# A change to a kernel

A Trainium2 kernel in raw Bass. Each change is traced through the code before it is run; then its result is given, and at the end why.

## The inputs

From the reference program:

~~~python
D_MODEL = 2048
BATCH = 1
SEQ = 256
DEPTH = 1
POOL_WINDOWS = (2, 4, 8, 16)
POOL_GROUPS = 4
POOL_WIDTH = D_MODEL // 2
POOL_GROUP_DIM = POOL_WIDTH // POOL_GROUPS
GLA_HEADS = 4
GLA_KEY_DIM = D_MODEL // 2
GLA_VALUE_DIM = D_MODEL
GLA_HEAD_K = GLA_KEY_DIM // GLA_HEADS
GLA_HEAD_V = GLA_VALUE_DIM // GLA_HEADS
GLA_GATE_RANK = 16
GLA_GATE_TAU = 16.0
GLA_CHUNK = 64
D_FF = -(-8 * D_MODEL // (3 * 256)) * 256
N_BRANCHES = 2
EPS = 1e-6
IN_SIZES = (POOL_WIDTH, GLA_KEY_DIM, GLA_KEY_DIM, GLA_VALUE_DIM, GLA_GATE_RANK, GLA_VALUE_DIM, N_BRANCHES * D_MODEL)
D_IN = sum(IN_SIZES)
DEPTH_2 = 2
MEM_TOKENS = 256
ROPE_THETA = 10000.0
Q_BLOCK = 128
MLA_HEADS = D_MODEL // 256
QK_NOPE_DIM = 128
QK_ROPE_DIM = 64
QK_HEAD_DIM = QK_NOPE_DIM + QK_ROPE_DIM
V_HEAD_DIM = 128
Q_LORA_RANK = D_MODEL // 4
KV_LORA_RANK = D_MODEL // 8
MLA_WIDTH = MLA_HEADS * V_HEAD_DIM
CONV_WIDTH = D_MODEL // 4
CONV_K = 3
MEM_HEADS = 4
MEM_HEAD_DIM = D_MODEL // 16
def setup_inputs(seed=0):
    out = dict(first_inputs(seed))
    for name, value in second_inputs(seed + 1).items():
        if name != "x":
            out[name + "_2"] = value
    return out
def setup_inputs(seed=0):
    import zlib
    import numpy as np
    out = dict(_drawn_inputs(seed))
    spreads = {}
    factors = {'b_branch_gates': 8.0,
     'q_norm_g_2': 8.0,
     'kv_norm_g_2': 8.0,
     'mem_norm_g_2': 8.0,
     'post_norm_g_2': 3.627}
    for name, (base, spread) in spreads.items():
        noise = np.random.default_rng([zlib.crc32(name.encode()), seed]).standard_normal(out[name].shape)
        drawn = base * np.exp(spread * noise) if base else spread * noise
        out[name] = __import__('jax').numpy.asarray(drawn.astype(out[name].dtype))
    for name, factor in factors.items():
        out[name] = (out[name] * factor).astype(out[name].dtype)
    return out
~~~

## The kernel

This version passes the check below. Parts that the changes do not touch are left out, as marked.

~~~python
from contextlib import ExitStack
import numpy as np
import concourse.bass as bass
from concourse import mybir
F32 = mybir.dt.float32
F32R = mybir.dt.float32r
I32 = mybir.dt.int32
ACT = mybir.ActivationFunctionType
ALU = mybir.AluOpType
AX = mybir.AxisListType
T = 256
DM = 2048
KD = DM // 128
DFF = 5632
EPS = 1e-6
NRAW, NSPLIT, AHEAD = 6, 4, 3
LEVELS = (64, 32, 16, 8, 4, 2, 1)
TWO_PI = 6.283185307179586
C_ID, C_M, C_MASK, C_INV = 0, 128, 128 + 1536, 128 + 1536 + 448
C_END = C_INV + 32
GAINS = {}
_at = 0
# ... lines 23 to 26 left out
G_END = _at
# ... lines 28 to 52 left out
class Queues:
    def __init__(self, nc, ctx):
        self.nc, self.ctx = nc, ctx
        self.engines = {"sync": nc.sync, "gpsimd": nc.gpsimd, "scalar": nc.scalar, "vector": nc.vector,
                        "tensor": nc.tensor}
        self.sems, self.count = {}, {}
        self.waited = {e: {} for e in self.engines}
    def sem(self, name):
        if name not in self.sems:
            self.sems[name] = self.ctx.enter_context(self.nc.semaphore(name))
            self.count[name] = 0
        return self.sems[name]
# ... lines 65 to 77 left out
    def pe(self, fn, *waits, stage="pe_bg"):
        return self.put("tensor", stage, fn, waits)
    def dve(self, fn, *waits, stage="dve_bg"):
        return self.put("vector", stage, fn, waits)
    def act(self, fn, *waits, stage="act_bg"):
        return self.put("scalar", stage, fn, waits)
    def pool(self, fn, *waits, stage="pool"):
        return self.put("gpsimd", stage, fn, waits)
    def dma(self, stage, out, in_, *waits):
        return self.put("sync", stage, lambda e: e.dma_start(out, in_), waits, by=16)
class Halves:
    def __init__(self, h, l):
        self.h, self.l, self.ready, self.read = h, l, {}, None
class Group:
    def __init__(self, act, cols, kts, per, fin, gain=None):
        self.act, self.cols, self.kts, self.per, self.fin, self.gain = act, cols, kts, per, fin, gain
        self.n = sum(w for _, w in cols)
        self.renews = ()
def turns(n):
    for _ in range(n):
        yield
def build(nc, a, cst, cpool, gains, out):
    with ExitStack() as ctx:
        q = Queues(nc, ctx)
        base = 1152
        def at(name, shape, off, dt=F32):
            return nc.alloc_sbuf_tensor_at(name, shape, dt, offset=base + int(off * 1024))
        ident = at("ident", [128, 128], 0)
        gain = at("gain", [128, G_END], 0.5)
        st = at("st", [128, 256], 1.5)
        junk = at("junk", [128, 512], 2.5)
        cM = at("cM", [128, 1536], 208.5, F32R)
        cM0 = at("cM0", [128, 1536], 188)
        cMask = at("cMask", [128, 448], 4.5)
        raw = [at(f"raw{i}", [128, 1024], 12 + 4 * i) for i in range(NRAW)]
        wh = [at(f"wh{i}", [128, 1024], 36 + 4 * i, F32R) for i in range(NSPLIT)]
        wl = [at(f"wl{i}", [128, 1024], 52 + 4 * i, F32R) for i in range(NSPLIT)]
        RA, RB, RC = 68, 100, 132
        def halves(name, nk, off_h, off_l):
            return Halves(at(name + "h", [128, nk, T], off_h, F32R), at(name + "l", [128, nk, T], off_l, F32R))
        pm = [ctx.enter_context(nc.psum_tensor(f"pm{i}", [128, 2, 512], F32)) for i in range(2)]
        pb = {i: ctx.enter_context(nc.psum_tensor(f"pb{i}", [128, 512], F32)) for i in (4, 5, 6, 7)}
        pm_free = [(), ()]
        bank_free = {4: (), 5: (), 6: (), 7: ()}
        busy = set()
        done = {}
        def acquire(*banks):
            for b in banks:
                if b not in busy:
                    busy.add(b)
                    return b
            return None
        def release(b, *tokens):
            bank_free[b] = tokens
            busy.discard(b)
        cols = [0]
        def stat(n):
            cols[0] += n
            return st[:, cols[0] - n:cols[0]]
        gens = []
        def spawn(g):
            gens.append(g)
        def pump():
            for g in list(gens):
                try:
                    next(g)
                except StopIteration:
                    gens.remove(g)
        def until(cond):
            n = 0
            while not cond():
                assert gens and n < 20000, "nothing left to wait for"
                pump()
                n += 1
        def gcol(name, i):
            o = GAINS[name][0] + i
            return gain[:, o:o + 1]
        t_c = [q.dma("d_c0", ident[:, :], cst[:, C_ID:C_ID + 128])]
        def split(ps_view, dst, kt0, n, gname, gi, toks):
            if gname is None:
                h = q.act(lambda e: e.activation(dst.h[:, kt0:kt0 + n, :], ps_view, ACT.Copy), *toks, stage="act_h")
                l = q.dve(lambda e: e.tensor_tensor(dst.l[:, kt0:kt0 + n, :], ps_view,
                                                    dst.h[:, kt0:kt0 + n, :].bitcast(F32), ALU.subtract),
                          h, stage="dve_l")
                for j in range(n):
                    dst.ready[kt0 + j] = l
                return l
            hs = []
            for j in range(n):
                hs.append(q.act(lambda e, j=j: e.activation(dst.h[:, kt0 + j, :], ps_view[:, j, :], ACT.Copy,
                                                      scale=gcol(gname, gi + j)), *toks, t_gain, stage="act_h"))
            for j in range(n):
                l = q.dve(lambda e, j=j: e.scalar_tensor_tensor(
                    dst.l[:, kt0 + j, :], ps_view[:, j, :], gcol(gname, gi + j),
                    dst.h[:, kt0 + j, :].bitcast(F32), ALU.mult, ALU.subtract), hs[-1], t_gain, stage="dve_l")
                dst.ready[kt0 + j] = l
            return l
        def transposes(src, toks, nft, dst, kt0, gname=None, gi=0, free=(), after=None, lead=2):
            pending = None
            yield from turns(lead)
            def evacuate(p):
                b, i, n, t = p
                view = pb[b][:, 0:n * T].rearrange("p (n t) -> p n t", t=T)
                l = split(view, dst, kt0 + i, n, gname, gi + i, (t, *free))
                release(b, l)
            for i in range(0, nft, 2):
                n = min(2, nft - i)
                while (b := acquire(6, 7)) is None:
                    if pending:
                        evacuate(pending)
                        pending = None
                    yield
                def run(e, i=i, n=n, b=b):
                    for j in range(n):
                        for half in range(2):
                            o = j * T + half * 128
                            ins = e.transpose(pb[b][:, o:o + 128], src(i + j, half), ident[:, :])
                    return ins
                t = q.pe(run, t_c[0], *bank_free[b], *toks(i), *(toks(i + 1) if n == 2 else ()), stage="pe_t")
                if pending:
                    evacuate(pending)
                pending = (b, i, n, t)
                if after is not None:
                    after(t)
                yield
            evacuate(pending)
        def copy_transposed(src, toks, nft, dst, put, free=(), after=None):
            yield from turns(2)
            for i in range(0, nft, 2):
                n = min(2, nft - i)
                while (b := acquire(6, 7)) is None:
                    yield
                def run(e, i=i, n=n, b=b):
                    for j in range(n):
                        for half in range(2):
                            o = j * T + half * 128
                            ins = e.transpose(pb[b][:, o:o + 128], src(i + j, half), ident[:, :])
                    return ins
                t = q.pe(run, t_c[0], *bank_free[b], *toks, stage="pe_t")
                yield
                view = pb[b][:, 0:n * T].rearrange("p (n t) -> p n t", t=T)
                c = q.act(lambda e, i=i, n=n, view=view: e.activation(dst(i, n), view, ACT.Copy), t, *free)
                release(b, c)
                for j in range(n):
                    put(i + j, c, t)
                yield
        def rstd(parts, n, toks, into):
            width = parts[1]
            s = parts[0]
            if n > 1:
                r = stat(2)
                t = q.dve(lambda e: e.tensor_reduce(r, s.rearrange("p (h c) -> p h c", h=2), AX.X, ALU.add), *toks)
                s2, toks = r, (t,)
            else:
                s2 = s
            v = stat(2)
            t = q.dve(lambda e: e.tensor_scalar(v, s2, 1.0 / width, EPS, ALU.mult, ALU.add), *toks)
            return q.pool(lambda e: e.tensor_tensor(into, v, neg_half, ALU.pow), t, t_nh)
        junk_t = [None]
        def squares(src, ssout, *toks):
            n = 1
            for d in src.shape[1:]:
                n *= d
            junk_t[0] = q.act(lambda e: e.activation(junk[:, 0:n], src, ACT.Square, accum_out=ssout),
                              *toks, junk_t[0])
            return junk_t[0]
        slabs, split_done, raw_count = [], [], [0]
        pe_done = []
        loads = {}
        def load(j):
            g, kts = slabs[j]
            r = raw[j % NRAW][:, 0:len(kts) * g.n].rearrange("p (k n) -> p k n", n=g.n)
            free = split_done[j - NRAW] if j >= NRAW else None
            o = 0
            for ap, w in g.cols:
                loads[j] = q.dma(f"d_w{j % NRAW}", r[:, :, o:o + w],
                                 ap[kts[0] * 128:(kts[-1] + 1) * 128, :].rearrange("(k p) n -> p k n", p=128), free)
                o += w
        def emit_split(j):
            g, kts = slabs[j]
            n = len(kts) * g.n
            r, h, l = raw[j % NRAW], wh[j % NSPLIT], wl[j % NSPLIT]
            free = pe_done[j - NSPLIT] if j >= NSPLIT else None
            if g.gain is None:
                th = q.act(lambda e: e.activation(h[:, 0:n], r[:, 0:n], ACT.Copy), loads[j], free, stage="act_w")
                tl = q.dve(lambda e: e.tensor_tensor(l[:, 0:n], r[:, 0:n], h[:, 0:n].bitcast(F32), ALU.subtract),
                           th, stage="dve_w")
            else:
                for i, k in enumerate(kts):
                    s = slice(i * g.n, (i + 1) * g.n)
                    th = q.act(lambda e, s=s, k=k: e.activation(h[:, s], r[:, s], ACT.Copy, scale=gcol(g.gain, k)),
                               loads[j], free, t_gain, stage="act_w")
                for i, k in enumerate(kts):
                    s = slice(i * g.n, (i + 1) * g.n)
                    tl = q.dve(lambda e, s=s, k=k: e.scalar_tensor_tensor(
                        l[:, s], r[:, s], gcol(g.gain, k), h[:, s].bitcast(F32), ALU.mult, ALU.subtract),
                        th, t_gain, stage="dve_w")
            split_done.append(tl)
            if j + NRAW < len(slabs):
                load(j + NRAW)
        def stream(groups):
            for g in groups:
                for i in range(0, len(g.kts), g.per):
                    slabs.append((g, g.kts[i:i + g.per]))
            for j in range(NRAW):
                load(j)
                if j < 3:
                    load_x(j + 1)
            for f in late_loads:
                spawn(f())
            pump()
            pump()
            n, pair = 0, 0
            for g in groups:
                until(lambda: pm_free[pair] is not None)
                acc, free = pm[pair], pm_free[pair]
                pm_free[pair] = None
                first, last = g.kts[0], g.kts[-1]
                for i in range(0, len(g.kts), g.per):
                    kts = g.kts[i:i + g.per]
                    while len(split_done) <= min(n + AHEAD, len(slabs) - 1):
                        emit_split(len(split_done))
                    h, l = wh[n % NSPLIT], wl[n % NSPLIT]
                    for m, k in enumerate(kts):
                        until(lambda: k in g.act.ready)
                        def run(e, k=k, m=m, h=h, l=l):
                            s = slice(m * g.n, (m + 1) * g.n)
                            for half in range(2):
                                t = slice(half * 128, half * 128 + 128)
                                o = acc[:, half, 0:g.n]
                                e.matmul(o, g.act.h[:, k, t], h[:, s], start=(k == first), stop=False)
                                e.matmul(o, g.act.h[:, k, t], l[:, s], start=False, stop=False)
                                ins = e.matmul(o, g.act.l[:, k, t], h[:, s], start=False, stop=(k == last))
                            return ins
                        tok = q.pe(run, split_done[n], g.act.ready[k], *free, stage="pe_w")
                        free = ()
                        pump()
                    pe_done.append(tok)
                    n += 1
                g.act.read = tok
                for act in g.renews:
                    act.ready.clear()
                def finish(g=g, acc=acc, tok=tok, pair=pair):
                    def free_now(*toks):
                        pm_free[pair] = toks
                    yield from g.fin(acc, tok, free_now)
                f = finish()
                if next(f, done) is not done:
                    spawn(f)
                pair = 1 - pair
            while gens:
                pump()
        late_loads = []
        x_in = a["x"].rearrange("b (h p) d -> p (b h) d", p=128)
        X0 = at("x0", [128, 2, DM], RC)
        t_x = []
        def load_x(c):
            t_x.append(q.dma(f"d_xc{c}", X0[:, :, c * 512:(c + 1) * 512], x_in[:, :, c * 512:(c + 1) * 512]))
        load_x(0)
        t_gain = q.dma("d_g", gain[:, :], gains)
        neg_half = stat(2)
        t_nh = q.pool(lambda e: e.memset(neg_half, -0.5))
        hT = halves("hT", 16, RA, RA + 16)
        rs1 = stat(2)
        ss1 = stat(8)
        def start():
            toks = []
            g = transposes(lambda ft, half: X0[:, half, ft * 128:(ft + 1) * 128], lambda ft: (t_x[ft // 4],), 16, hT, 0,
                           "mix_pre", lead=0, after=lambda t: done.update(x0T=t))
            for i, _ in enumerate(g):
                if i < 8:
                    half, c = i // 4, i % 4
                    toks.append(squares(X0[:, half, c * 512:(c + 1) * 512], ss1[:, half * 4 + c:half * 4 + c + 1], t_x[c]))
                yield
            done["x0sq"] = toks[-1]
            done["rs1"] = rstd((ss1, DM), 4, toks, rs1)
        spawn(start())
        w_in = a["w_in"][0]
        o_p, o_q, o_k, o_v, o_g, o_r, o_gl = 0, 1024, 2048, 3072, 5120, 5136, 7184
        p_tm = at("p_tm", [128, 2, 1024], RB)
        dT = at("dT", [128, 8, T], RB + 16)
        poolM = at("poolM", [128, 2, 4, T], RC + 16)
        wpool = at("wpool", [128, 8, T], RC + 24)
        paT = halves("paT", 8, RC + 32, RC + 40)
        def fin_p(c):
            def fin(acc, tok, free_now):
                yield
                while "rs1" not in done:
                    yield
                for half in range(2):
                    t = q.act(lambda e, half=half: e.activation(
                        p_tm[:, half, c * 512:(c + 1) * 512], acc[:, half, :], ACT.Copy, scale=rs1[:, half:half + 1]),
                        tok, done["rs1"])
                free_now(t)
                yield from turns(2)
                for i in range(2):
                    ft0 = 4 * c + 2 * i
                    while (b := acquire(4, 5)) is None:
                        yield
                    def run(e, ft0=ft0, b=b):
                        for j in range(2):
                            for h in range(2):
                                ins = e.matmul(pb[b][:, j * T:(j + 1) * T], p_tm[:, h, (ft0 + j) * 128:(ft0 + j + 1) * 128],
                                               poolM[:, h, ft0 // 2, :], start=(h == 0), stop=(h == 1))
                        return ins
                    t1 = q.pe(run, t, done["pm"], *bank_free[b])
                    yield
                    t2 = q.dve(lambda e, ft0=ft0, b=b: e.tensor_copy(
                        dT[:, ft0:ft0 + 2, :], pb[b][:, :].rearrange("p (n t) -> p n t", t=T)), t1)
                    def run2(e, ft0=ft0, b=b):
                        for j in range(2):
                            for h in range(2):
                                ins = e.matmul(pb[b][:, j * T:(j + 1) * T], wpool[:, ft0 + h, j * 128:(j + 1) * 128],
                                               dT[:, ft0 + h, :], start=(h == 0), stop=(h == 1))
                        return ins
                    yield from turns(2)
                    t3 = q.pe(run2, t2, done["wp"])
                    yield
                    l = split(pb[b][:, :].rearrange("p (n t) -> p n t", t=T), paT, ft0, 2, "pool", ft0, (t3,))
                    release(b, l)
                    done["pool_pe"] = t3
                    done["pool_dve"] = l
                    yield
            return fin
        la = at("la", [128, 2, 1024], RB + 8)
        laH = at("laH", [128, 2, 1024], RB, F32R)
        laL = at("laL", [128, 2, 1024], RB + 8, F32R)
        latmp = at("latmp", [128, 4, 512], RB + 24)
        wgu = at("wgu", [17, 1024], 214.5)
        glr = at("glr", [128, 2, 16], 219.5)
        glrT = at("glrT", [32, T], 218.5)
        def constants():
            done["pm"] = q.dma("d_pm", poolM[:, :, :, :].rearrange("p a g t -> p (a g t)"), cpool)
            yield from turns(4)
            done["wp"] = q.dma("d_wp", wpool[:, :, :], a["w_pool"][0].rearrange("g (c p) d -> p (g c) d", p=128))
            yield from turns(4)
            q.dma("d_wgu", wgu[0:16, :], a["w_gate_up"][0])
            done["wgu"] = q.dma("d_wgu", wgu[16:17, :], a["b_gate"])
            yield
            q.dma("d_cm", cM0[:, :], cst[:, C_M:C_M + 1536])
            t = q.dma("d_cm", cMask[:, :], cst[:, C_MASK:C_MASK + 448])
            yield from turns(4)
            done["cM"] = q.dve(lambda e: e.tensor_copy(cM[:, :], cM0[:, :]), t)
        late_loads.append(constants)
        t_one = q.dve(lambda e: e.memset(glrT[:, :], 1.0))
        def fin_g(acc, tok, free_now):
            while "rs1" not in done:
                yield
            for half in range(2):
                t = q.act(lambda e, half=half: e.activation(glr[:, half, :], acc[:, half, 0:16], ACT.Copy,
                                                            scale=rs1[:, half:half + 1]), tok, done["rs1"])
            free_now(t)
            yield from turns(2)
            while (b := acquire(6, 7)) is None:
                yield
            def run(e):
                for half in range(2):
                    ins = e.transpose(pb[b][0:16, half * 128:half * 128 + 128], glr[:, half, :], ident[:, :])
                return ins
            t = q.pe(run, t, t_c[0], *bank_free[b], stage="pe_t")
            yield
            t = q.dve(lambda e: e.tensor_copy(glrT[0:16, :], pb[b][0:16, 0:T]), t, t_one)
            release(b, t)
            yield from turns(2)
            tl = []
            for i in range(4):
                half, c = i // 2, i % 2
                while (b := acquire(4, 5)) is None:
                    yield
                t1 = q.pe(lambda e, half=half, c=c, b=b: e.matmul(
                    pb[b][:, :], glrT[0:17, half * 128:half * 128 + 128], wgu[:, c * 512:(c + 1) * 512],
                    start=True, stop=True), t, done["wgu"], *bank_free[b])
                yield
                lo = la[:, half, c * 512:(c + 1) * 512]
                t2 = q.dve(lambda e, lo=lo, b=b: e.tensor_scalar(lo, pb[b][:, :], 0.0, None, ALU.min), t1)
                tm = latmp[:, i, :]
                t3 = q.dve(lambda e, lo=lo, tm=tm, b=b: e.scalar_tensor_tensor(tm, lo, -2.0, pb[b][:, :],
                                                                               ALU.mult, ALU.add), t2)
                release(b, t3)
                yield
                t4 = q.act(lambda e, tm=tm: e.activation(tm, tm, ACT.Exp, scale=-1.0), t3)
                tl.append((lo, tm, t2, t4))
            yield
            ends = []
            for lo, tm, t2, t4 in tl:
                t5 = q.act(lambda e, tm=tm: e.activation(tm, tm, ACT.Ln, bias=1.0), t4)
                ends.append((lo, tm, t2, t5))
            yield
            while 7 not in paT.ready:
                yield
            yield from turns(2)
            parts = []
            for i, (lo, tm, t2, t5) in enumerate(ends):
                parts.append((lo, i // 2, slice((i % 2) * 512, (i % 2) * 512 + 512), q.dve(
                    lambda e: e.tensor_tensor(lo, lo, tm, ALU.subtract), t2, t5)))
                yield
            yield from turns(2)
            th = []
            for lo, half, cs, t6 in parts:
                th.append(q.act(lambda e: e.activation(laH[:, half, cs], lo, ACT.Copy), t6, done["pool_pe"]))
                yield
            yield from turns(2)
            for (lo, half, cs, _), t7 in zip(parts, th):
                t8 = q.dve(lambda e: e.tensor_tensor(laL[:, half, cs], lo, laH[:, half, cs].bitcast(F32), ALU.subtract), t7)
                yield
            done["la"] = t8
        HV = [at(f"hv{h}", [128, 2, 512], RC + 8 * h) for h in range(4)]
        HQ = [at(f"hq{h}", [128, 2, T], RC + 8 * h + 4) for h in range(4)]
        HK = [at(f"hk{h}", [128, 2, T], RC + 8 * h + 6) for h in range(4)]
        oTp = [halves(f"oT{h}", 4, RC + 8 * h, RC + 8 * h + 4) for h in range(4)]
        class Heads:
            read = None
            ready = {}
            class part:
                def __init__(self, which):
                    self.which = which
                def __getitem__(self, i):
                    p, k, t = i
                    return (oTp[k // 4].h if self.which == "h" else oTp[k // 4].l)[p, k % 4, t]
            h, l = part("h"), part("l")
        oT = Heads()
        oT.ready = {}
        STG = [at(f"stg{i}", [128, 2, 512], 180 + 4 * i) for i in range(2)]
        G2 = [at(f"g2{i}", [128, 2, 512], 200.5 + 4 * i) for i in range(2)]
        ring4 = [STG[0], STG[1], G2[0], G2[1]]
        ring4_free = [(), (), (), ()]
        TMP = at("TMP", [128, 2, 448], 188)
        AT = at("AT", [128, 3, 128], 192)
        E = at("E", [128, 2, 8, T], RB + 16)
        hin = {}
        def take4():
            for i in range(4):
                if ring4_free[i] is not None:
                    f = ring4_free[i]
                    ring4_free[i] = None
                    return i, f
            return None
        def fin_qk(h):
            def fin(acc, tok, free_now):
                while done["head"] < h - 2 or (s := take4()) is None:
                    yield
                i, f = s
                S = ring4[i]
                for half in range(2):
                    t = q.act(lambda e, half=half: e.activation(S[:, half, :], acc[:, half, :], ACT.Copy,
                                                                scale=rs1[:, half:half + 1]), tok, done["rs1"], *f)
                free_now(t)
                w = (done["x0T"], done["x0sq"], done["pool_pe"])
                last = []
                def put(ft, c, tr):
                    hin[h, "q" if ft < 2 else "k"] = c
                    last.append(tr)
                yield from copy_transposed(lambda ft, half: S[:, half, ft * 128:(ft + 1) * 128], (t,), 4,
                                           lambda i, n: (HQ if i == 0 else HK)[h][:, :, :], put, free=w)
                ring4_free[s[0]] = (last[-1],)
            return fin
        def fin_v(h):
            def fin(acc, tok, free_now):
                for half in range(2):
                    t = q.act(lambda e, half=half: e.activation(HV[h][:, half, :], acc[:, half, :], ACT.Copy,
                                                                scale=rs1[:, half:half + 1]), tok, done["rs1"],
                              done["x0T"], done["x0sq"], done["pool_pe"])
                free_now(t)
                hin[h, "v"] = t
                yield
                spawn(head(h))
            return fin
        rsil = {}
        def fin_r(h):
            def fin(acc, tok, free_now):
                while (s := take4()) is None:
                    yield
                i, f = s
                for half in range(2):
                    t = q.act(lambda e, half=half: e.activation(ring4[i][:, half, :], acc[:, half, :], ACT.Silu,
                                                                scale=rs1[:, half:half + 1]), tok, *f)
                free_now(t)
                rsil[h] = (i, t)
                yield
            return fin
# ... lines 558 to 560 left out
        def head(h):
# ... lines 562 to 564 left out
            Q, K, V = HQ[h], HK[h], HV[h]
# ... lines 566 to 568 left out
            def decay_exp(b, ft, half, lo, t1):
                ts = slice(half * 128, half * 128 + 128)
                t = q.act(lambda e: e.activation(E[:, ft, lo:lo + 4, ts],
                                                 pb[b][:, :].rearrange("p (l t) -> p l t", l=4), ACT.Exp),
                          t1, *done["e_free"])
                fr[b] = (t,)
                return t
            for ft in range(2):
                for half in range(2):
                    c0 = h * 256 + ft * 128
                    for b, lo, o in ((4, 0, 0), (5, 4, 512 + 512 * half)):
                        def sums(e):
                            e.matmul(pb[b][:, :], laH[:, half, c0:c0 + 128], cM[:, o:o + 512], start=True, stop=False)
                            return e.matmul(pb[b][:, :], laL[:, half, c0:c0 + 128], cM[:, o:o + 512], start=False, stop=True)
                        t1 = q.pe(sums, lat, done["cM"], *fr[b])
                        if pending:
                            decay_exp(*pending)
# ... lines 586 to 601 left out
            def levels(e, half, b):
                ts = slice(half * 128, half * 128 + 128)
                for l, m in enumerate(LEVELS):
                    for ft in range(2):
                        rhs = E[:, ft, l, ts].rearrange("p (b s m) -> p b s m", s=2, m=m)[:, :, 1, :]
                        ins = e.matmul(pb[b][:, l * 64:l * 64 + 64], E[:, ft, l, ts], rhs, start=(ft == 0), stop=(ft == 1))
                return ins
            def blocks(e):
                for half in range(2):
                    ts = slice(half * 128, half * 128 + 128)
                    for ft in range(2):
                        e.matmul(pb[b2][:, ts], K[:, ft, ts], Q[:, ft, ts], start=(ft == 0), stop=(ft == 1))
                for ft in range(2):
                    ins = e.matmul(pb[b2][:, 256:384], E[:, ft, 7, 0:128], E[:, ft, 7, 128:256], start=(ft == 0),
                                   stop=(ft == 1))
                return ins
# ... lines 618 to 649 left out
            R = ring4[ri]
            to0 = q.pe(lambda e: e.matmul(pb[4][:, :], AT[:, 0, :], V[:, 0, :], start=True, stop=True),
                       ta[0], hin[h, "v"], *fr[4])
            def second(e):
                e.matmul(pb[5][:, :], AT[:, 2, :], V[:, 0, :], start=True, stop=False)
                return e.matmul(pb[5][:, :], AT[:, 1, :], V[:, 1, :], start=False, stop=True)
            to = q.pe(second, tc, ta[1], *fr[5])
            yield
            for half, tok in ((0, to0), (1, to)):
                po = pb[4 + half]
                ts2 = squares(po[:, :], osq[:, half:half + 1], tok)
                v1, r1 = stat(1), ors[:, half:half + 1]
                t = q.dve(lambda e: e.tensor_scalar(v1, osq[:, half:half + 1], 1.0 / 512, EPS, ALU.mult, ALU.add), ts2)
# ... lines 663 to 685 left out
        BI = [at(f"bi{i}", [128, 512], 196.5 + 2 * i) for i in range(2)]
# ... lines 687 to 690 left out
        def load_bias(n, *w):
            if n < 8:
                c, br = n // 2, n % 2
                bi_in[n] = q.dma(f"d_bi{n % 2}", BI[n % 2][:, :],
                                 b_br[br:br + 1, c * 512:(c + 1) * 512].broadcast_to([128, 512]), *w)
        def biases():
            yield from turns(60)
            load_bias(0)
            yield
            load_bias(1)
        late_loads.append(biases)
        def fin_gate(c, br):
# ... lines 703 to 705 left out
            def fin(acc, tok, free_now):
# ... lines 707 to 710 left out
                G = ring4[r]
# ... lines 712 to 721 left out
        def fin_branch(c, br):
            def fin(acc, tok, free_now):
# ... lines 724 to 726 left out
                G = ring4[r]
# ... lines 728 to 744 left out
        X = at("X", [128, 2, DM], RC)
        WO = at("WO", [128, 2, DM], RC + 16)
        BC = at("BC", [128, DM], RC + 32)
        MEM = at("MEM", [128, 2, DM], RC + 40)
# ... lines 749 to 752 left out
        def root(ssq, tok):
            r = stat(2)
            return r, rstd((ssq, DM), 4, [tok], r)
        def fin_out(c, WOt, BCt, bct, ssq, tag, prior=()):
            def fin(acc, tok, free_now):
# ... lines 758 to 760 left out
                for half in range(2):
                    w.append(squares(acc[:, half, :], ssq[:, half * 4 + c:half * 4 + c + 1], tok))
                cs = slice(c * 512, (c + 1) * 512)
                if c == 3:
# ... lines 765 to 772 left out
        def residual(tag, WOt, Xt, ssq, xt, dstT, gname, sq_next, rs_next, free, out_dma=False):
# ... lines 774 to 778 left out
            def add(c, pieces=1):
                for i in range(pieces):
                    w = 512 // pieces
                    add_piece(c, slice(c * 512 + i * w, c * 512 + (i + 1) * w), i)
            def add_piece(c, cs, i):
                for half in range(2):
                    txs[c, half, i] = txs[c, half] = q.dve(lambda e, half=half: e.scalar_tensor_tensor(
                        Xt[:, half, cs], WOt[:, half, cs], r[:, half:half + 1], Xt[:, half, cs], ALU.mult, ALU.add),
                        tr, done[tag, c][0], xt())
# ... lines 788 to 798 left out
            for c in range(4):
# ... lines 800 to 804 left out
                for half in range(2):
                    sq.append(squares(Xt[:, half, c * 512:(c + 1) * 512],
                                      sq_next[:, half * 4 + c:half * 4 + c + 1], txs[c, half]))
            done["rs", tag] = rstd((sq_next, DM), 4, sq, rs_next)
            done["xT", tag] = (lastt[-1], sq[-1])
        ssw, ss2, rs2 = stat(8), stat(8), stat(2)
        def bcast(name, dst, src, *w):
            done[name] = q.dma("d_bc", dst[:, :], src.broadcast_to([128, DM]), *w)
        def reload_x(w):
            for c in range(4):
                yield from turns(3)
                t = q.dma("d_x", X[:, :, c * 512:(c + 1) * 512], x_in[:, :, c * 512:(c + 1) * 512], *w)
            done["X"] = t
        def mem_prep():
# ... lines 819 to 832 left out
            for _ in transposes(lambda ft, half: MEM[:, half, ft * 128:(ft + 1) * 128], lambda ft: (tm[ft // 4],), 16, memT, 0,
                                free=(hT.read,), lead=2):
                if i < 8:
                    half, c = i // 4, i % 4
                    sq.append(squares(MEM[:, half, c * 512:(c + 1) * 512], ssm[:, half * 4 + c:half * 4 + c + 1], tm[c]))
                i += 1
                yield
            done["rsm"] = rstd((ssm, DM), 4, sq, rsm)
        ssm, rsm = stat(8), stat(2)
        MST = [at(f"mst{i}", [128, 2, 512], 188 + 4 * i) for i in range(2)]
        def fin_mk(l):
            def fin(acc, tok, free_now):
                while "rsm" not in done:
                    yield
                S = MST[l]
                for half in range(2):
                    t = q.act(lambda e, half=half: e.activation(S[:, half, :], acc[:, half, :], ACT.Copy,
                                                                scale=rsm[:, half:half + 1]), tok, done["rsm"])
                free_now(t)
                def put(ft, c, tr):
                    done["mkT", l] = c
                yield from copy_transposed(lambda ft, half: S[:, half, ft * 128:(ft + 1) * 128], (t,), 4,
                                           lambda i, n: mkT[l][:, i:i + n, :], put)
            return fin
        def fin_mv(l):
            def fin(acc, tok, free_now):
                while "rsm" not in done:
                    yield
                for half in range(2):
                    t = q.act(lambda e, half=half: e.activation(mv[l][:, half, :], acc[:, half, :], ACT.Copy,
                                                                scale=rsm[:, half:half + 1]), tok, done["rsm"])
                free_now(t)
                done["mv", l] = t
                yield
            return fin
        facc = at("facc", [128, 2, DM], RC + 16)
        FST = [at(f"fst{i}", [128, 2, 512], RC + 32 + 4 * i) for i in range(2)]
# ... lines 870 to 874 left out
        def take2(free_list):
            for i in range(len(free_list)):
                if free_list[i] is not None:
                    f = free_list[i]
                    free_list[i] = None
                    return i, f
            return None
        fT_free = [(), ()]
        def fin_fgate(c):
            def fin(acc, tok, free_now):
                while (s := take2(fst_free)) is None or ("rs", "wo1") not in done:
                    yield
                i, f = s
                for half in range(2):
                    t = q.act(lambda e, half=half: e.activation(FST[i][:, half, :], acc[:, half, :], ACT.Silu,
                                                                scale=rs2[:, half:half + 1]), tok, done["rs", "wo1"], *f)
                free_now(t)
                fhold[c] = (i, t)
                yield
            return fin
        def fin_fup(c, part, kt0):
            def fin(acc, tok, free_now):
# ... lines 897 to 899 left out
                S = FST[i]
# ... lines 901 to 914 left out
        def fin_down(part, c):
            def fin(acc, tok, free_now):
# ... lines 917 to 927 left out
                if part == 3:
                    w = []
                    yield
                    for half in range(2):
                        w.append(squares(facc[:, half, cs], ssf[:, half * 4 + c:half * 4 + c + 1], t))
                    if c == 3:
                        done["r", "ffn"] = root(ssf, w[-1])
# ... lines 935 to 963 left out
        def rope_tables():
# ... lines 965 to 980 left out
            def step(fn):
                nonlocal t
                t = q.dve(fn, t)
# ... lines 984 to 999 left out
            pi = 3.1415925
            step(lambda e: e.tensor_scalar(nl, r, pi, -pi, ALU.min, ALU.max))
            t = q.act(lambda e: e.activation(sinT[:, :, :], nl, ACT.Sin), t)
            ts = t
# ... lines 1004 to 1006 left out
            yield
            step(lambda e: e.tensor_scalar(r, r, pi, -pi, ALU.min, ALU.max))
            tc = q.act(lambda e: e.activation(cosT[:, :, :], r, ACT.Sin), t)
            done["rope"] = (ts, tc)
        done["rope_free"] = None
        done["ropeo_free"] = ()
        def rope(src, dst, heads, toks, free):
            x1, x2 = src
            d1, d2 = dst
# ... lines 1016 to 1018 left out
            v = [r[:, :, 0:heads, :] for r in rtmp]
            w = (*toks, *done["rope"], done["rope_free"])
            q.dve(lambda e: e.tensor_tensor(v[0], x1, cb, ALU.mult), *w)
            t1 = q.dve(lambda e: e.tensor_tensor(v[1], x2, sb_, ALU.mult))
# ... lines 1023 to 1030 left out
        def layer(l):
# ... lines 1032 to 1040 left out
            def rs_tok():
                return done["rs", src_tag]
            def need_rs():
                return ("rs", src_tag) in done
            def take_s2():
                return take2(s2_free)
            def prior():
                return (done["prior", l],)
            def fin_ql(acc, tok, free_now):
# ... lines 1050 to 1052 left out
                S = S2[i]
# ... lines 1054 to 1056 left out
                free_now(t)
                w = [squares(S[:, half, :], ssq[:, half:half + 1], t) for half in range(2)]
                ent["rsq"] = rstd((ssq, 512), 1, w, rsq)
                yield
# ... lines 1061 to 1064 left out
            def fin_kv(acc, tok, free_now):
# ... lines 1066 to 1068 left out
                S = S2[i]
# ... lines 1070 to 1072 left out
                free_now(t)
                w = [squares(S[:, half, 0:256], sskv[:, half:half + 1], t) for half in range(2)]
                ent["rskv"] = rstd((sskv, 256), 1, w, rskv)
                kp = S[:, :, 256:320].rearrange("p h (o d) -> p h o d", o=1)
# ... lines 1077 to 1085 left out
                def put(ft, c, x):
                    ent["kpe"] = c
                    done["kpd_free"] = x
# ... lines 1089 to 1091 left out
            def fin_qm(acc, tok, free_now):
# ... lines 1093 to 1095 left out
                S = S2[i]
# ... lines 1097 to 1101 left out
                def put(ft, c, x):
                    ent["qm", ft] = c
                    lt.append(x)
# ... lines 1105 to 1108 left out
            def fin_gt(g):
                def fin(acc, tok, free_now):
                    while not need_rs():
                        yield
                    for half in range(2):
                        t = q.act(lambda e, half=half: e.activation(gates[g][:, half, :], acc[:, half, :], ACT.Silu,
                                                                    scale=rs[:, half:half + 1]), tok, rs_tok(), *prior(),
                                  done.get(("gate_free", g)))
                    free_now(t)
                    ent["gate", g] = t
                    yield
                return fin
            def attend(lane, scores, keys, v, scale, gate_ap, gate_key, kt, extra):
# ... lines 1122 to 1125 left out
                P, PT = Pt[lane], PTt[lane]
                parts = scores
                def run(e):
                    for qh in range(2):
                        for n, (ql, kr) in enumerate(parts):
                            ins = e.matmul(pb[bank][:, qh * T:qh * T + T], ql(qh), kr, start=(n == 0),
                                           stop=(n == len(parts) - 1))
                    return ins
                t1 = q.pe(run, *keys, *bank_free[bank])
# ... lines 1135 to 1148 left out
                def turn(e):
                    for kk in range(2):
                        for qh in range(2):
                            ins = e.transpose(pb[b][:, kk * T + qh * 128:kk * T + qh * 128 + 128],
                                              P[:, qh, kk * 128:kk * 128 + 128], ident[:, :])
                    return ins
# ... lines 1155 to 1160 left out
                def pv(e):
                    for qh in range(2):
                        for kk in range(2):
                            ins = e.matmul(pb[bank][:, qh * 128:qh * 128 + 128], PT[:, kk, qh * 128:qh * 128 + 128], v(kk),
                                           start=(kk == 0), stop=(kk == 1))
                    return ins
# ... lines 1167 to 1185 left out
                def one(lane):
                    for h in (lane, lane + 2):
                        hs = slice(h * 128, h * 128 + 128)
                        e7, e8 = yield from attend(
                            lane, [(lambda qh, h=h: qmT[:, h, qh * 128:qh * 128 + 128], mkT[l][:, h, :])],
                            (ent["qm", h], done["mkT", l], done["mv", l]),
                            lambda kk, hs=hs: mv[l][:, kk, hs], 128.0 ** -0.5, gates[3][:, :, hs], ("gate", 3), 12 + h,
                            (done["gla_end"],))
                        ent["mem_end", lane] = e7
                        done["gate_free", 3] = e8
                    ent["mem", lane] = True
# ... lines 1197 to 1200 left out
            def fin_uq(j):
                def fin(acc, tok, free_now):
# ... lines 1203 to 1206 left out
                    S = S2[i][:, :, 0:384]
# ... lines 1208 to 1217 left out
                    def put(ft, c, x):
                        ent["qT", 2 * j + ft] = c
                        lt.append(x)
                    yield from copy_transposed(lambda ft, half: S[:, half, ft * 192:ft * 192 + 128], (t,), 2,
                                               lambda i, n: qT[:, 2 * j:2 * j + 2, :], put, free=prior())
                    def put2(ft, c, x):
                        ent["qTr", j] = c
                        done["ropeo_free"] = (x,)
# ... lines 1226 to 1229 left out
            def fin_ukv(j):
                def fin(acc, tok, free_now):
# ... lines 1232 to 1236 left out
                    S = S2[i]
# ... lines 1238 to 1248 left out
                    def put(ft, c, x):
                        ent["kT", 2 * j + ft] = c
                        lt.append(x)
# ... lines 1252 to 1278 left out
            def fin_gc(acc, tok, free_now):
                while (s := take_s2()) is None:
                    yield
                i, f = s
                for half in range(2):
                    t = q.act(lambda e, half=half: e.activation(S2[i][:, half, :], acc[:, half, :], ACT.Copy,
                                                                scale=rs[:, half:half + 1]), tok, rs_tok(), *f)
                free_now(t)
                ent["gc"] = (i, t)
                yield
            def fin_xi(acc, tok, free_now):
# ... lines 1290 to 1292 left out
                S = S2[i]
# ... lines 1294 to 1301 left out
                def put(ft, c, x):
                    lt.append(x)
                    cp.append(c)
# ... lines 1305 to 1333 left out
                    def run(e, i=i, b=b):
                        for j in range(2):
                            for half in range(2):
                                ins = e.transpose(pb[b][:, j * T + half * 128:j * T + half * 128 + 128],
                                                  Gt[:, half, (i + j) * 128:(i + j) * 128 + 128], ident[:, :])
                        return ins
# ... lines 1340 to 1352 left out
            def fin_o(c):
                inner = fin_out(c, WO2, BC3, lambda: done.get(("bco", l)), sso, f"lay{l}",
                                prior=(lambda: ent["att", 0], lambda: ent["att", 1]))
                def fin(acc, tok, free_now):
                    if c == 0:
                        bcast(("bco", l), BC3, a["post_norm_g_2"][l:l + 1, :], ent["att", 0], ent["att", 1])
                    yield from inner(acc, tok, free_now)
                return fin
            def G(act, w, c0, n, fin, kts, per=2):
                return Group(act, [(w[:, c0:c0 + n], n)], kts, per, fin)
# ... lines 1363 to 1376 left out
        def stat2(lane):
            return lanes[lane]
        rs4, ss4 = stat(2), stat(8)
        k16 = list(range(16))
        def G(act, w, c0, n, fin, kts=k16, per=2, gain=None):
            return Group(act, [(w[:, c0:c0 + n], n)], kts, per, fin, gain)
        groups = [G(hT, w_in, o_p + 512 * c, 512, fin_p(c)) for c in range(2)]
        groups.append(G(hT, w_in, o_g, 16, fin_g, per=16))
# ... lines 1385 to 1397 left out
        def mark_fin(acc, tok, free_now):
            done["yb"] = tok
            spawn(mem_prep())
            spawn(rope_tables())
            yield from f0(acc, tok, free_now)
# ... lines 1403 to 1409 left out
        def out_fin(acc, tok, free_now):
            spawn(residual("wo1", WO, X, ssw, lambda: done["X"], x2T, "ffn_pre", ss2, rs2, lambda: (mixT.read,)))
            yield from f1(acc, tok, free_now)
# ... lines 1413 to 1418 left out
        def gate_up(part):
            c0, n = parts[part]
            return [g for i in range(n) for g in (
                G(x2T, wg, 512 * (c0 + i), 512, fin_fgate(c0 + i)),
                G(x2T, wu, 512 * (c0 + i), 512, fin_fup(c0 + i, part, 4 * i)))]
        def down(part):
            c0, n = parts[part]
            rows = wd[c0 * 512:(c0 + n) * 512, :]
            return [G(fT[part % 2], rows, 512 * c, 512, fin_down(part, c), list(range(4 * n))) for c in range(4)]
# ... lines 1428 to 1430 left out
        def ffn_fin(acc, tok, free_now):
            spawn(residual("ffn", facc, X, ssf, lambda: None, xT3, "pre0", ss3, rs3, lambda: (x2T.read,)))
            yield from f2(acc, tok, free_now)
            done["prior", 0] = tok
# ... lines 1435 to 1439 left out
        def l0_fin(acc, tok, free_now):
            spawn(residual("lay0", WO2, X, sso0, lambda: None, xT3, "pre1", ss4, rs4, lambda: (xT3.read,)))
            yield from f3(acc, tok, free_now)
            done["prior", 0] = done["prior", 1] = tok
# ... lines 1444 to 1449 left out
        def l1_fin(acc, tok, free_now):
            spawn(residual("lay1", WO2, X, sso1, lambda: None, None, None, None, None, None, out_dma=True))
            yield from f4(acc, tok, free_now)
# ... lines 1453 to 1456 left out
        def _(sync):
            sync.wait_ge(q.sems["d_out"], done["out"][1])
_INS = ["x", "w_in", "w_gate_up", "b_gate", "w_pool", "w_branch_a", "w_branch_b", "b_branch_gates", "w_out",
        "norm_mix_post", "w_ffn_gate", "w_ffn_up", "w_ffn_down", "norm_ffn_post", "mem_2", "positions_2", "w_in_2",
        "w_uq_2", "w_ukv_2", "w_mk_2", "w_mv_2", "w_o_2", "post_norm_g_2"]
def layout(inputs):
    cols = {
        "mix_pre": inputs["norm_mix_pre"][0], "ffn_pre": inputs["norm_ffn_pre"][0],
        "pre0": inputs["pre_norm_g_2"][0], "pre1": inputs["pre_norm_g_2"][1],
        "mem0": inputs["mem_norm_g_2"][0], "mem1": inputs["mem_norm_g_2"][1],
        "q0": inputs["q_norm_g_2"][0], "q1": inputs["q_norm_g_2"][1],
        "kv0": inputs["kv_norm_g_2"][0], "kv1": inputs["kv_norm_g_2"][1],
        "gla": inputs["gla_norm"][0], "pool": inputs["pool_scale"][0],
        "conv0": inputs["conv_w_2"][0], "conv1": inputs["conv_w_2"][1],
    }
    return np.ascontiguousarray(np.concatenate([np.asarray(cols[n]).reshape(-1, 128).T for n in GAINS], axis=1))
def kernel(**inputs):
# ... lines 1474 to 1482 left out
    for n, v in arrays.items():
        feed[f"in_{n}"] = v
        a[n] = nc.dram_tensor(f"in_{n}", v.shape, mybir.dt.from_np(v.dtype), kind="ExternalInput").ap()
    out = nc.dram_tensor("out_0", (1, T, DM), F32, kind="ExternalOutput").ap()
# ... lines 1487 to 1490 left out
~~~

## The check

Each version is built for the chip and then run in the instruction-level simulator with its race detector on. The run must end, and the outputs must be finite and agree with the reference within bounds. A version can fail by a data race, a semaphore race, a deadlock, NaN or inf, wrong values, a read of memory that it has not written, or a refusal by the build. The simulator fills memory that was never written with NaN and refuses most reads of bytes that still belong to an earlier tile.

## Change 1, to the kernel above

~~~diff
--- before.py
+++ after.py
@@ -281,8 +281,8 @@
                     slabs.append((g, g.kts[i:i + g.per]))
             for j in range(NRAW):
                 load(j)
-                if j < 3:
-                    load_x(j + 1)
+                if j in (1, 2, 3):
+                    load_x(len(t_x))
             for f in late_loads:
                 spawn(f())
             pump()
@@ -295,7 +295,7 @@
                 first, last = g.kts[0], g.kts[-1]
                 for i in range(0, len(g.kts), g.per):
                     kts = g.kts[i:i + g.per]
-                    while len(split_done) <= min(n + AHEAD, len(slabs) - 1):
+                    while len(split_done) <= min(n + min(AHEAD, 1 + n // 2), len(slabs) - 1):
                         emit_split(len(split_done))
                     h, l = wh[n % NSPLIT], wl[n % NSPLIT]
                     for m, k in enumerate(kts):
@@ -345,8 +345,8 @@
             g = transposes(lambda ft, half: X0[:, half, ft * 128:(ft + 1) * 128], lambda ft: (t_x[ft // 4],), 16, hT, 0,
                            "mix_pre", lead=0, after=lambda t: done.update(x0T=t))
             for i, _ in enumerate(g):
-                if i < 8:
-                    half, c = i // 4, i % 4
+                if 0 < i < 9:
+                    c, half = (i - 1) // 2, (i - 1) % 2
                     toks.append(squares(X0[:, half, c * 512:(c + 1) * 512], ss1[:, half * 4 + c:half * 4 + c + 1], t_x[c]))
                 yield
             done["x0sq"] = toks[-1]
~~~

### Trace

1. Hunks.
 - Hunk 1: in `stream`, `load_x` is issued after raw loads 1, 2, 3 instead of 0, 1, 2, with argument `len(t_x)`. It touches X0 and semaphores `d_xc1..3`.
 - Hunk 2: the split look-ahead becomes `min(AHEAD, 1 + n // 2)`. It touches `raw`, `wh`, `wl`, `split_done`, `pe_done`.
 - Hunk 3: in `start`, the guard `i < 8` becomes `0 < i < 9`, and the order becomes chunk-major. It touches X0, junk, and the `ss1` columns.

2. Hunk 1: does `len(t_x)` give the right chunk? `load_x(0)` runs before `stream`, so the length is 1. At j=1 chunk 1 is appended, at j=2 chunk 2, at j=3 chunk 3. Each has its own semaphore and a disjoint 512-column slice. `start` is only appended to `gens` by `spawn`; its first `next` is in the `pump()` after this loop, when `t_x` has four entries. Index `t_x[ft // 4]` reaches at most 3. The addressing is sound.

3. Hunk 2: can `emit_split(j)` index a missing `pe_done[j - 4]`, or can slab n be used unsplit?
 - n=0: limit 0+1, slabs 0 and 1 split.
 - n=1: limit 2, slab 2 split.
 - n=2: limit 4, slabs 3 and 4; slab 4 needs `pe_done[0]`, and two entries exist.
 - n=3: limit 5, slab 5 needs `pe_done[1]`.
 - n=4: limit 7, slabs 6 and 7 need `pe_done[2]` and `pe_done[3]`; four entries exist.
 - From there the limit is n+3, needing `pe_done[n-1]`, up to the cap `len(slabs) - 1` at the tail.
 Slab n is always split before use, since the limit is at least n+1 or the last slab. `loads[6]` is issued by `emit_split(0)` under `split_done[0]`, so raw reuse keeps its wait. The half buffers keep theirs: `act_w` waits for `pe_done[j-4]`, and `dve_w` follows that through `th`. All waits name tokens already made, so no cycle arises.

4. Hunk 3: which square goes with which i? i=1 gives c=0 half 0; i=2 gives c=0 half 1; i=3 and 4 give c=1; i=5 and 6 give c=2; i=7 gives c=3 half 0; i=8 gives c=3 half 1. The column is `half * 4 + c`, so each i owns a distinct column, and column 7 belongs to i=8 alone. `t_x[c]` matches the chunk read, and junk is serialized through `junk_t[0]`.

5. Does `enumerate(g)` reach i=8? `transposes` is called with `lead=0`, so `turns(0)` yields nothing. The loop `range(0, 16, 2)` has eight trips, each with one closing `yield`. Extra yields come only while `acquire(6, 7)` returns None. Trip 1 takes bank 6 and leaves it pending. Trip 2 takes bank 7, then evacuates and releases 6. Trip 3 takes 6, then releases 7. Trip 8 takes 7 and releases 6. No trip finds both busy on its own account.

6. Could another generator hold 6 or 7 and add a yield? The others alive are `constants` and `biases`, and neither acquires a bank. Group finishers are spawned only after a group's last k. The first group needs `hT.ready` for k=14 and 15, set by the final `evacuate(pending)`, which runs on the ninth `next` and ends the generator without yielding. So there are exactly eight yields, i = 0..7. The old guard accepted eight values; the new one accepts seven.

7. Is column 7 written elsewhere before its read? `ss1 = stat(8)` reserves eight fresh columns of `st`; the printed memsets touch `neg_half` and `glrT`. `stat` never hands out a column twice. The only printed writer of `ss1` is the `squares` call. Then `rstd((ss1, DM), 4, toks, rs1)` reduces `s.rearrange("p (h c) -> p h c", h=2)`, all eight columns. Half 1 sums columns 4..7 including the unwritten one, which holds the NaN fill. The `tensor_scalar` and the `pow` carry it into `rs1[:, 1]`, and `fin_p` scales its second half by that.

8. Does `done["x0sq"]` still cover X0 reads? Its token is the c=3, half 0 square, last in the chain; later writers into RC wait on it. That wait suffices for the squares issued.

9. Weighing: hunks 1 and 2 close. Hunk 3 loses the eighth sum of squares on every schedule, because the generator is one yield short. The cause is a read of an unwritten `ss1` column. The memory is filled with NaN rather than refused, so the forecast is a NaN met at the first `tensor_reduce` of `rstd`, with an unwritten-read report as the near alternative.

Verdict before the run: it produces NaN or inf (chance of passing: 3 in 100).

### Result

The version read memory that it had not written, or went out of bounds.

~~~text
RuntimeError: Attempt to read data for sbuf tensor st_51 (id: 8) accessed memory that's partially uninitialized
~~~

## Trying a fix

Steps 6 and 7 found this fault: `st_51` is `st`, partially uninitialized because column 7 of `ss1` gets no square before `tensor_reduce`. The repair must issue the eighth square before `rstd`; completing `toks` after the loop keeps the later start and chunk-major order.

~~~diff
--- before.py
+++ after.py
@@ -350,4 +350,7 @@
                     toks.append(squares(X0[:, half, c * 512:(c + 1) * 512], ss1[:, half * 4 + c:half * 4 + c + 1], t_x[c]))
                 yield
+            while len(toks) < 8:
+                c, half = len(toks) // 2, len(toks) % 2
+                toks.append(squares(X0[:, half, c * 512:(c + 1) * 512], ss1[:, half * 4 + c:half * 4 + c + 1], t_x[c]))
             done["x0sq"] = toks[-1]
             done["rs1"] = rstd((ss1, DM), 4, toks, rs1)
~~~

The loop leaves seven tokens, so the added `while` issues c=3, half 1 into column 7, and an extra yield could not duplicate it. `done["x0sq"]` and `rstd` then take the complete list. The square waits on `t_x[3]` and on the chain through `junk_t[0]`, and adds no yield or storage. The remaining risk is a second fault in the altered look-ahead that the early stop hid; steps 2 and 3 make that unlikely. Chance of passing: 93 in 100.

The patched version passed the check.

The run confirms that all of `ss1` is written before `rstd` reads it, and that no second fault appears in the check; the patched version was not run on a chip. The patch cures the fault: the missing sum is computed, and it gives up neither the one-turn delay nor the chunk-major order. Hunks 1 and 2 passed only together with hunk 3, so neither is proven alone.

## Why change 1 failed

The deciding rule is that whatever a `tensor_reduce` reads must have been written first; the reduce in `rstd` reads all eight columns of `ss1`. The message supplies the refusal of unwritten bytes, the code the missing column. Before the change, `i < 8` accepted exactly the eight values that the generator delivers. By the code a chip would be harmed too (not run): the reduce would add whatever that column held, and half 1 would be scaled wrongly.

The trace in hindsight. The trace found the right cause but not the kind of failure: it put a NaN first and kept the unwritten read as the alternative. Steps 5 and 6 decided the case and hold, as does step 7 up to the reduce that reads the unwritten column.

Step 9 is false in "The memory is filled with NaN rather than refused": the run stopped at a refused read. Step 7's NaN travelling on to `rs1[:, 1]` was therefore not reached.

The patched version leaves hunks 1 and 2 as they were, so its pass supports in the simulator the closures of steps 2 and 3.

To carry over. When work hung on a generator's yields is delayed by one trip, count the yields and confirm that the last item is still issued before anything that reads its result. A read of unwritten bytes can be refused at the read itself, before any NaN reaches a result.
